# A change to a kernel

A Trainium2 kernel in raw Bass. Each change is traced through the code before it is run; then its result is given, and at the end why.

## The inputs

From the reference program:

~~~python
D_MODEL = 1024
BATCH = 1
SEQ = 1024
DEPTH = 1
DEC_BATCH = 8
DEC_SEQ = 8
PAST_LEN = 2048
PAGE_SIZE = 128
N_Q_HEADS = 8
N_KV_HEADS = 2
HEAD_DIM = 64
WINDOW = 128
ATTN_BLOCK = 128
N_MLSTM_HEADS = 4
MLSTM_HEAD_DIM = 128
MLSTM_CHUNK = 64
N_GROUPS = 4
EXPERTS_PER_GROUP = 8
N_EXPERTS = N_GROUPS * EXPERTS_PER_GROUP
TOP_K = 2
D_EXPERT = 512
MOE_BLOCK = 128
EPS = 1e-6
NEG_INF = -1e30
ATTN_Q_W = N_Q_HEADS * HEAD_DIM
ATTN_KV_W = N_KV_HEADS * HEAD_DIM
MLSTM_W = N_MLSTM_HEADS * MLSTM_HEAD_DIM
SPLITS = [ATTN_Q_W, ATTN_KV_W, ATTN_KV_W, MLSTM_W, MLSTM_W, MLSTM_W, MLSTM_W, N_MLSTM_HEADS, N_MLSTM_HEADS, D_MODEL, D_MODEL]
D_IN_PROJ = sum(SPLITS)
kernel_name = "hybrid_swa_mlstm_hmoe_step"
_drawn_inputs = setup_inputs
def setup_inputs(seed: int = 0) -> dict:
    key = jax.random.key(seed)
    ks = jax.random.split(key, 32)
    f32 = jnp.float32
    L = DEPTH
    H, dm = N_MLSTM_HEADS, MLSTM_HEAD_DIM
    w_buf = min(WINDOW, PAST_LEN)
    def nrm(k, shape, scale):
        return jax.random.normal(k, shape, f32) * scale
    return {
        "x_prompt": nrm(ks[0], (BATCH, SEQ, D_MODEL), 1.0),
        "x_sample": nrm(ks[1], (DEC_BATCH, DEC_SEQ, D_MODEL), 1.0),
        "cache_k": nrm(ks[2], (L, DEC_BATCH, w_buf, N_KV_HEADS, HEAD_DIM), 1.0),
        "cache_v": nrm(ks[3], (L, DEC_BATCH, w_buf, N_KV_HEADS, HEAD_DIM), 1.0),
        "state_C": nrm(ks[4], (L, DEC_BATCH, H, dm, dm), 0.1),
        "state_n": nrm(ks[5], (L, DEC_BATCH, H, dm), 0.1),
        "state_m": nrm(ks[6], (L, DEC_BATCH, H), 1.0),
        "attn_norm_w": 1.0 + nrm(ks[7], (L, D_MODEL), 0.02),
        "w_in": nrm(ks[8], (L, D_MODEL, D_IN_PROJ), D_MODEL ** -0.5),
        "q_norm_w": 1.0 + nrm(ks[9], (L, HEAD_DIM), 0.02),
        "k_norm_w": 1.0 + nrm(ks[10], (L, HEAD_DIM), 0.02),
        "attn_sinks": nrm(ks[11], (L, N_Q_HEADS), 0.5),
        "mlstm_i_bias": nrm(ks[12], (L, H), 0.1),
        "mlstm_f_bias": jnp.linspace(3.0, 6.0, H, dtype=f32)[None] + nrm(ks[13], (L, H), 0.1),
        "mlstm_norm_w": 1.0 + nrm(ks[14], (L, MLSTM_W), 0.02),
        "w_proj_attn": nrm(ks[15], (L, ATTN_Q_W, D_MODEL), ATTN_Q_W ** -0.5),
        "w_proj_mlstm": nrm(ks[16], (L, MLSTM_W, D_MODEL), MLSTM_W ** -0.5),
        "w_out": nrm(ks[17], (L, D_MODEL, D_MODEL), D_MODEL ** -0.5),
        "ffn_norm_w": 1.0 + nrm(ks[18], (L, D_MODEL), 0.02),
        "w_router_group": nrm(ks[19], (L, D_MODEL, N_GROUPS), D_MODEL ** -0.5),
        "b_router_group": nrm(ks[20], (L, N_GROUPS), 0.01),
        "w_router_expert": nrm(ks[21], (L, D_MODEL, N_EXPERTS), D_MODEL ** -0.5),
        "b_router_expert": nrm(ks[22], (L, N_EXPERTS), 0.01),
        "w_gate_e": nrm(ks[23], (L, N_EXPERTS, D_MODEL, D_EXPERT), D_MODEL ** -0.5),
        "w_up_e": nrm(ks[24], (L, N_EXPERTS, D_MODEL, D_EXPERT), D_MODEL ** -0.5),
        "w_down_e": nrm(ks[25], (L, N_EXPERTS, D_EXPERT, D_MODEL), D_EXPERT ** -0.5),
    }
def setup_inputs(seed=0):
    import zlib
    import numpy as np
    out = dict(_drawn_inputs(seed))
    spreads = {}
    factors = {'b_router_expert': 2.808}
    for name, (base, spread) in spreads.items():
        noise = np.random.default_rng([zlib.crc32(name.encode()), seed]).standard_normal(out[name].shape)
        drawn = base * np.exp(spread * noise) if base else spread * noise
        out[name] = jnp.asarray(drawn.astype(out[name].dtype))
    for name, factor in factors.items():
        out[name] = (out[name] * factor).astype(out[name].dtype)
    return out
~~~

## The kernel

This version passes the check below. Parts that the changes do not touch are left out, as marked.

~~~python
from contextlib import ExitStack, contextmanager
from dataclasses import dataclass
from typing import Callable
import concourse.bass as bass
import numpy as np
from concourse import mybir
F32 = mybir.dt.float32
F32R = mybir.dt.float32r
I32 = mybir.dt.int32
BF16 = mybir.dt.bfloat16
U32 = mybir.dt.uint32
ALU = mybir.AluOpType
ACT = mybir.ActivationFunctionType
AX = mybir.AxisListType
P = 128
D = 1024
KD = D // P
TP = 1024
TS = 64
SB, ST = 8, 8
T = TP + TS
NT = TP // P
HQ, HKV, DH = 8, 2, 64
G = HQ // HKV
H, DM = 4, 128
# ... lines 26 to 33 left out
CW = CTOK // NCH
NGT = 2 * D // P
NEG = -1e30
EPS = 1e-6
# ... lines 38 to 49 stand in the diff
PIECE = KD * FE // 2
# ... lines 51 to 59 left out
class Own:
    def __init__(self, eng, sem, base=0):
        self.eng, self.sem, self.base, self.n = eng, sem, base, 0
    def link(self, ins):
        self.n += 1
        ins.then_inc(self.sem, 1)
        self.eng.wait_ge(self.sem, self.base + self.n)
def bc(ap, axis, n):
    shape = list(ap.shape)
    return ap.unsqueeze(axis).broadcast_to(shape[:axis] + [n] + shape[axis:])
# ... lines 70 to 84 left out
def project(nc, a, S):
    with ExitStack() as ctx:
        sem = ctx.enter_context(stage_semaphores(nc, S["left"]))
        sb = lambda n, s, dt=F32: ctx.enter_context(nc.sbuf_tensor(n, s, dt))
        width = (CW + 2 * H, CW)
        room, ring = S["room_at"], 4 * KD * CW
        parts = (("w_ring", F32), ("w_hi", F32R), ("w_lo", F32R))
        w_ring, w_hi, w_lo = ([sb(f"{n}0", [P, KD, width[0]], dt), nc.alloc_sbuf_tensor_at(f"{n}1", [P, KD, CW], dt, offset=room + i * ring)]
                              for i, (n, dt) in enumerate(parts))
        f_hi, f_lo = S["f_hi"], S["f_lo"]
        half = (NT + 1) * CW
# ... lines 96 to 100 left out
        junk = early[:, 0:D]
# ... lines 102 to 107 left out
        wprev, wdiag = sb("wprev", [H, 16]), sb("wprev_diag", [H, 16, H])
# ... lines 109 to 115 stand in the diff
        banks = [S["gate_banks"][:, 512 * b:512 * b + 512] for b in range(3)]
        banks += [ctx.enter_context(nc.psum_tensor(f"pj{b}", [P, 512], F32)) for b in range(3, 8)]
# ... lines 118 to 123 left out
        w_hi_ready, w_lo_ready = ([sem(f"w_{n}_ready{v}") for v in range(2)] for n in ("hi", "lo"))
# ... lines 125 to 133 left out
        rows_dve, rows_exp, wdiag_ready, turned_full, rows_stored = (sem("pj_" + n) for n in ("rows_dve", "rows_exp", "wdiag_ready", "turned_full", "rows_stored"))
# ... lines 135 to 146 left out
        with nc.Block() as block:
# ... lines 148 to 181 left out
            def _(sp):
# ... lines 183 to 208 left out
                empty = [a[f"group_rows{g}"] for g in range(NG)] + [a["first_rows"]]
                sp.wait_ge(zeros_ready, 1)
                for n in range(NCH - 2):
                    sp.wait_ge(w_lo_ready[n % 2], n // 2 + 2 - n % 2)
                    load(n + 2)
# ... lines 214 to 220 stand in the diff
                sp.dma_start(a["row_c"], r_i[:]).then_inc(rows_stored, 16)
                sp.dma_start(a["m_prompt"][0, 0].rearrange("(h o) -> h o", o=1), r_m[:, TP - 1:TP]).then_inc(rows_stored, 16)
                sp.dma_start(a["m_sample"][0].rearrange("b h -> h b"), m_last[:, 8:16]).then_inc(rows_stored, 16)
# ... lines 224 to 233 left out
                sp.wait_ge(rows_stored, 48)
# ... lines 235 to 413 left out
                    dve.tensor_tensor(wdiag[:], bc(wprev[:], 2, H), bc(S["ident"][0:H, 0:H], 1, 16), ALU.mult).then_inc(wdiag_ready, 1)
# ... lines 415 to 486 left out
                            ins = pe.transpose(banks[6 + h][:, k * P:k * P + r], x_tile[t][:r, c:c + P], S["ident"][:r, :r])
# ... lines 488 to 536 left out
    for base, step, cm in ((WIN, -1, 1), (0, 1, -1)):
        own.link(pool.affine_select(out=bias[:], in_=bias[:], pattern=[[0, HQ], [step, 2 * P]], compare_op=ALU.is_ge,
                                    fill=NEG, base=base, channel_multiplier=cm))
    for m, n in ((S["causal"], P), (S["causal_seq"], TS)):
        own.link(pool.memset(m[:n, :], 0.0))
        own.link(pool.affine_select(out=m[:n, :], in_=m[:n, :], pattern=[[1, n]], compare_op=ALU.is_ge, fill=NEG,
                                    base=0, channel_multiplier=-1))
    m = S["causal_seq"][:TS, :].rearrange("s (b t) -> s b t", t=ST)
    own.link(pool.affine_select(out=m, in_=m, pattern=[[-ST, SB], [0, ST]], compare_op=ALU.is_ge, fill=NEG,
                                base=0, channel_multiplier=1))
# ... lines 547 to 555 left out
def mix_prompt(nc, a, S):
    with ExitStack() as ctx:
        sem = ctx.enter_context(stage_semaphores(nc, S["left"]))
        sb = lambda n, s, dt=F32: ctx.enter_context(nc.sbuf_tensor(n, s, dt))
        ps = lambda n, c: ctx.enter_context(nc.psum_tensor(n, [P, c], F32))
        GB, XA, XB, XC = S["gate_banks"], ps("xa", 1024), ps("xb", 1024), ps("xc", 512)
        sb("gate_weights", [P, 4 * KD * P])
        used = S["room_at"]
        def place(name, shape):
            nonlocal used
            used += 4 * int(np.prod(shape[1:]))
            return nc.alloc_sbuf_tensor_at(name, shape, F32, offset=used - 4 * int(np.prod(shape[1:])))
# ... lines 568 to 570 left out
        x_hi, x_lo, mixed = S["x_hi"], S["x_lo"], S["mixed"][:].rearrange("p (k t) -> p k t", k=KD)
# ... lines 572 to 790 left out
                    dve.tensor_tensor(S["hT"][:, :, bass.ds(t * P, P)], XC[:, :].rearrange("p (h t) -> p h t", h=H),
                                      bc(S["mnw"][:], 2, P), ALU.mult).then_inc(s["hT_done"], 1)
# ... lines 793 to 973 left out
def sample_and_merge(nc, a, S, R):
    NK = WIN + TS
    with ExitStack() as ctx:
        sem = ctx.enter_context(stage_semaphores(nc))
        sb = lambda n, s, dt=F32: ctx.enter_context(nc.sbuf_tensor("s_" + n, s, dt))
# ... lines 979 to 982 left out
        base = S["f_lo_at"]
# ... lines 984 to 992 left out
        gi, p_i, cols = sb("row_ids", [P, 4], I32), sb("partition_id", [P, 1], I32), sb("row_cols", [P, 4])
# ... lines 994 to 1008 left out
        TILE = 4 * KD * P
        w_raw = [S["w_proj0"]["raw"], S["w_ring1_raw"]]
        w_lo, w_hi = ([S["w_proj0"][n], at(f"g_w_{n}1", [P, KD, P], dt, S["room_at"] + TILE * (2 + i))]
                      for i, n, dt in ((0, "lo", F32R), (1, "hi", F32R)))
# ... lines 1013 to 1019 left out
        mixed, x_lo, x_hi = S["mixed"][:].rearrange("p (k t) -> p k t", k=KD), S["x_lo"], S["x_hi"]
# ... lines 1021 to 1028 left out
        R.last_gate, R.last_bank = gate[2], MB
# ... lines 1030 to 1214 left out
                    dve.tensor_tensor(x_lo[:, k:k + 4, o:o + n], mixed[:, k:k + 4, o:o + n], x_hi[:, k:k + 4, o:o + n].bitcast(F32), ALU.subtract).then_inc(s["x_lo_ready"], 1)
# ... lines 1216 to 1371 left out
                dve.tensor_tensor(S["hT"][:, :, TP:T], XC[:, 0:256].rearrange("p (h t) -> p h t", h=H), bc(S["mnw"][:], 2, TS), ALU.mult).then_inc(s["hT_ready"], 1)
# ... lines 1373 to 1526 left out
class Room:
    def __init__(self, nc, at, size):
        self.nc, self.at, self.end = nc, at, at + size
    def place(self, name, shape, dt=F32, size=4):
        at = self.at
        self.at += -(-size * int(np.prod(shape[1:])) // 32) * 32
        assert self.at <= self.end, (name, self.at, self.end)
        return self.nc.alloc_sbuf_tensor_at(name, shape, dt, offset=at)
def route(nc, a, S, R, room, banks, sem, first_gate_hi):
    sb = lambda n, s, dt=F32: room.place("r_" + n, s, dt)
    Y, (XT, LG, RK) = banks[0:2], banks[2:]
# ... lines 1538 to 1542 left out
    w_hi, w_lo = R.w_out_hi, R.w_out_lo
    assert m_at + 16 * KD * P == R.w_hi_at + 4 * KD * D + 16 * KD * P
    free = lambda i: S["featT"][:, :, (3 + i) * P + TS:(4 + i) * P + TS]
    square_out, xhT, ffn_w = (free(i) for i in range(3))
    down1 = R.w_out[:, KD // 2:KD, :].rearrange("p k d -> p (k d)")
    junk = down1[:, 2 * KD * P:3 * KD * P]
    xh = [xh_both[:, u * D:(u + 1) * D] for u in range(2)]
    by_k = lambda ap: ap.rearrange("p (k t) -> p k t", k=KD)
    bias = sb("b_router", [P, NG + NE])
    ssq, rs = sb("ssq", [P, 1]), sb("rs", [P, 1])
# ... lines 1553 to 1557 left out
    both, before = sb("both", [P, NT + 1, NE]), sb("before", [P, NT + 2, NE])
# ... lines 1559 to 1562 left out
    NR, MAIN, WOF = NT + 1, NT - 1, 512 - NE
    pick = junk[:, 0:2 * NR * NE].rearrange("p (j t e) -> p j t e", j=2, e=NE)
    rank, home_row, extra, dest = (sb(n, [P, 2 * NR]) for n in ("rank", "home_of", "extra_of", "dest_f"))
    by_choice = lambda ap: ap[:].rearrange("p (j t) -> p j t", j=2)
    hot_at = room.at
    hot_tok = sb("hot_token", [P, 2, NR, NE])
    iota_i = nc.alloc_sbuf_tensor_at("r_iota_i", [P, P], I32, offset=hot_at)
# ... lines 1570 to 1578 stand in the diff
        xt_full xhT_ready lg_full ng_ready gexp_ready dm_ready d_exp_ready tile_done ranks_full s_hot_ready
        pair_done counts_full home_full home_ready idx_ready consts xn_stored weighted_ready weights_full cleared""".split()
    s = {n: sem("r_" + n) for n in names}
    R.weights_known, R.x2_stored, R.y_begun = sem("r_weights_known"), sem("r_x2_stored"), sem("r_y_begun")
    last_scaled, last_joined = sem("r_last_scaled"), sem("r_last_joined")
    R.y_full, R.rows_known, R.last_known = s["y_full"], sem("r_rows_known"), sem("r_last_known")
    R.ordered, order_own, R.facts_known = sem("r_ordered"), sem("r_order_own"), sem("r_facts_known")
    def choices_kept(dve):
        R.order = Own(dve, order_own)
        dve.wait_ge(R.x2_stored, 16 * NR)
        dve.wait_ge(R.y_begun, 16 * NR)
        dve.tensor_copy(R.own_row, dest[:])
        dve.tensor_scalar(R.token, tok[:], -1.0, None, ALU.add).then_inc(R.ordered, 1)
    def places(dve):
        L = R.order.link
# ... lines 1594 to 1605 stand in the diff
        L(dve.tensor_scalar(blk, blk, MAGIC, None, ALU.add))
        dve.tensor_scalar(blk, blk, -MAGIC, None, ALU.add)
# ... lines 1608 to 1614 stand in the diff
        for j in range(2):
            dve.tensor_copy(half(other_pos, j), half(pos, 1 - j))
# ... lines 1617 to 1620 left out
    def facts(dve):
        L, F, OUT = R.order.link, R.fact, float(SKIP)
        high, blk, group, rel, slot, pos, other_pos, other_slot, rel_other, kept, general, early = R.temps
        two = lambda ap: ap.rearrange("p (j t) -> p j t", j=2)
# ... lines 1625 to 1631 stand in the diff
        L(dve.tensor_tensor(linked, high, apart, ALU.is_gt))
# ... lines 1633 to 1653 left out
    R.places, R.facts = places, facts
    R.choices_kept = choices_kept
# ... lines 1656 to 1700 left out
    def on_gpsimd(pool):
# ... lines 1702 to 1709 left out
        c.link(pool.memset(upper[:], 1.0))
# ... lines 1711 to 1718 stand in the diff
        c.link(pool.tensor_copy(limits[:], iota_i[:, 0:NX]))
        c.link(pool.iota(iota_i[:, 0:NT + 1], pattern=[[P, NT + 1]], base=1, channel_multiplier=1))
        c.link(pool.tensor_copy(tok[:], iota_i[:, 0:NT + 1]))
        c.link(pool.affine_select(out=tok[:, NT:NT + 1], in_=tok[:, NT:NT + 1], pattern=[[0, 1]], compare_op=ALU.is_ge,
                                  fill=0.0, base=TS - 1, channel_multiplier=-1))
# ... lines 1724 to 1730 left out
        pool.wait_ge(R.x2_stored, 16 * (NT + 1))
        pool.wait_ge(R.y_begun, 16 * (NT + 1))
# ... lines 1733 to 1779 left out
    def on_vector(dve):
# ... lines 1781 to 1849 left out
        for i, k in enumerate(LATE_K):
            dve.wait_ge(s["w_hi_ready"], i + 1)
# ... lines 1852 to 1858 stand in the diff
            step(t, t % 2, P)
        once = Own(dve, s["dve_once"])
        L = once.link
        def ranks(banks, t0, nt):
            counted = banks[:, 0:nt * NE].rearrange("p (t e) -> p t e", e=NE)
            for j in range(2):
                L(dve.tensor_tensor(pick[:, j, t0:t0 + nt], counted, hot[:, j, t0:t0 + nt], ALU.mult))
# ... lines 1866 to 1873 stand in the diff
            for j in range(2):
                L(dve.tensor_tensor(hot_tok[:, j, t0:t0 + nt], hot[:, j, t0:t0 + nt], bc(tok[:, t0:t0 + nt], 2, NE), ALU.mult))
# ... lines 1876 to 1887 left out
        dve.wait_ge(s["lg_full"], NR)
# ... lines 1889 to 1910 left out
        dve.tensor_tensor(pdm[:], p2[:], p1[:], ALU.subtract).then_inc(s["dm_ready"], 1)
# ... lines 1912 to 1927 left out
        L(dve.reduce_sum(nb[:], over, axis=AX.X))
# ... lines 1929 to 1936 stand in the diff
        L(dve.memset(start[:], 1.0))
# ... lines 1938 to 1944 left out
        L(dve.scalar_tensor_tensor(dest[:], rank[:], SLOTS - 0.5, extra[:], ALU.is_gt, ALU.mult))
        L(dve.tensor_tensor(dest[:], dest[:], rank[:], ALU.add))
# ... lines 1947 to 1953 stand in the diff
                if k in LATE_K:
                    pe.wait_ge(s["w_lo_ready"], n - len(EARLY_K) + 1)
                hi, lo = R.m0_hi[:, k, :], R.m0_lo[:, k, :]
                for half in range(2):
                    cols = slice(512 * half, 512 * half + 512)
# ... lines 1959 to 1962 left out
        def product(t, u, r, half):
            if half == 0:
                pe.wait_ge(s["m_ready"], t + 1)
            cols = slice(512 * half, 512 * half + 512)
            for k in range(KD):
                hi, lo = m_hi[u][:, k, 0:r], m_lo[u][:, k, 0:r]
# ... lines 1969 to 1994 left out
        def count(bank, t0, nt):
            n, tiles = nt * NE, slice(t0, t0 + nt)
            pe.matmul(bank[:, 0:n], upper[:], both[:, tiles].rearrange("p t e -> p (t e)"), start=True, stop=False)
            return pe.matmul(bank[:, 0:n], S["ones"][:], before[:, tiles].rearrange("p t e -> p (t e)"), start=False, stop=True)
# ... lines 1999 to 2005 stand in the diff
            for _ in range(n):
                pe.matmul(LG[:SLOTS, P:4 * P], R.first_hi[:, 0, 0:SLOTS], R.first_hi[:, 0, P:4 * P], start=True, stop=True)
        R.spare_products = spare_products
# ... lines 2009 to 2016 left out
        pe.matmul(XT[:, 2 * NE:3 * NE], S["ones"][:], before[:, NR], start=True, stop=True).then_inc(s["counts_full"], 1)
# ... lines 2018 to 2020 left out
        home_rows(range(MAIN, NR), False, True).then_inc(s["home_full"], 1)
        spare_products(8)
        pe.wait_ge(s["weighted_ready"], 1)
        home_rows(range(NR), True, True, WOF).then_inc(s["weights_full"], 1)
        spare_products(4)
    return Programs(on_sync, on_gpsimd, on_scalar, on_vector, on_tensor)
def load_piece(sp, a, R, e, u, i, j):
    name, half = ("w_gate_e", "w_up_e", "w_down_e")[i], (KD, KD, FE // P)[i] // 2
# ... lines 2029 to 2031 left out
def load_expert(sp, a, R, e, u, parts=(0, 1, 2)):
    for i in parts:
# ... lines 2034 to 2043 stand in the diff
    def place(name, shape, dt=F32):
        nonlocal used
# ... lines 2046 to 2054 stand in the diff
        nonlocal used
# ... lines 2056 to 2060 left out
    iota_i = nc.alloc_sbuf_tensor_at("e_iota_i", [P, SLOTS], I32, offset=at)
    cmp = nc.alloc_sbuf_tensor_at("e_compared", [1, NX, NE], BF16, offset=at)
    bx = nc.alloc_sbuf_tensor_at("e_block_expert_f", [1, NX], F32, offset=at + 2 * NX * NE)
    row = spare("iota_row", [P, SLOTS], BF16, 2)
    table, fields = R.table, R.fields
# ... lines 2066 to 2069 left out
    rows_stored, y_stored, s_stored = [sem(f"e_rows_stored{g}") for g in range(NG)], sem("e_y_stored"), sem("e_s_stored")
    first_rows_stored, first_loaded = [sem(f"e_first_rows_stored{b}") for b in range(NG)], sem("e_first_loaded")
    first_rest_loaded = [sem(f"e_first_rest_loaded{b}") for b in range(NG)]
    hi_ready, lo_ready, done = ([sem(f"e_{n}_{i}") for i in ("gate", "up", "down")] for n in ("w_hi_ready", "w_lo_ready", "done"))
    def raw(i, u, j):
        half = (KD, KD, KF)[i] // 2
        return R.w[u][i][:, half * j:half * j + half, :]
    def lo(i, u, j):
        return low[u][i][:, PIECE * j:PIECE * (j + 1)].rearrange("p (k c) -> p k c", k=(KD, KD, KF)[i] // 2)
    def hi(i, step, j):
# ... lines 2080 to 2087 left out
    def rest_before(tt):
# ... lines 2089 to 2095 stand in the diff
            for j in range(2):
# ... lines 2097 to 2125 left out
    def on_gpsimd(pool):
        group_rows, first_rows, ys = [a[f"group_rows{g}"] for g in range(NG)], a["first_rows"], a["y_sample"].rearrange("b t d -> (b t) d")
        at = lambda ap: bass.IndirectOffsetOnAxis(ap=ap, axis=0)
        def get(to, table, index, rows):
            return pool.indirect_dma_start(to, None, table, at(index), bounds_check=rows - 1, oob_is_err=False)
# ... lines 2131 to 2151 left out
        def out(b):
# ... lines 2153 to 2158 left out
            if b < NE - NG:
                put(rows_at(b), column(b, OWN_ROW), group_rows[b % NG], GROUP).then_inc(rows_stored[b % NG], 16)
# ... lines 2161 to 2165 left out
        def rest(b):
            pool.wait_ge(rows_stored[b % NG], 16 * (b // NG))
            if b < 2 * NG:
                pool.wait_ge(first_rows_stored[b - NG], 16)
# ... lines 2170 to 2172 left out
            get(yb[rows_at(b)][:], group_rows[b % NG], column(b, OTHER_ROW), GROUP).then_inc(rest_loaded[rows_at(b)], 16)
# ... lines 2174 to 2177 left out
        def residual(b):
            pool.wait_ge(rest_loaded[rows_at(b)], rest_count(b) - 16)
# ... lines 2180 to 2187 stand in the diff
                for j in range(2):
                    n = j * NR + t
                    pool.indirect_dma_start(a["slot_info"], at(R.info_at[:r, n:n + 1]), R.info[:r, n, :].bitcast(F32), None).then_inc(s["info_stored"], 16)
        pool.wait_ge(R.x2_stored, 16 * NR)
        pool.tensor_copy(R.first_at[:], R.token_of[:, 0:2 * NG]).then_inc(s["first_ready"], 1)
# ... lines 2193 to 2197 left out
        pool.tensor_copy(row[:], iota_i[:]).then_inc(s["row_ready"], 1)
# ... lines 2199 to 2241 left out
        y_at, sample_at, first_at, y_before, sample_before = ([fields[u][:, n - Y_ROW:n - Y_ROW + 1] for u in range(2)]
                                                              for n in (Y_ROW, SAMPLE_ROW, FIRST_ROW, Y_BEFORE, SAMPLE_BEFORE))
        pool.tensor_copy(fields[1][:], table[:, (FIRST_GENERAL - 1) * INFO + Y_ROW:(FIRST_GENERAL - 1) * INFO + X_ROW]).then_inc(s["fields_ready"], 1)
        pool.wait_ge(s["fields_ready"], 1)
        with pool.Fori(FIRST_GENERAL // 2, more + 1) as tt:
            for u in range(2):
                b = 2 * tt + u
                rows_landed(b - 2)
                pool.tensor_copy(fields[u][:], table[:, bass.ds(b * INFO + Y_ROW, X_ROW - Y_ROW)]).then_inc(s["fields_ready"], 1)
# ... lines 2251 to 2257 stand in the diff
                pool.sem_inc(s["idx_seen"], 1)
                get(xb[u][:], a["xh2"], idx[u][:, 0:1], T).then_inc(xb_loaded[u], 16)
                pool.wait_ge(first_loaded, 16 * (b - FIRST_GENERAL + 1))
# ... lines 2261 to 2263 left out
                get(yb[2 + u][:], a["y_prompt"][0], y_before[u], TP).then_inc(rest_loaded[2 + u], 16)
                pool.wait_ge(rest_loaded[2 + u], rest_before(tt) + 16)
                pool.sem_inc(s["idx_seen"], 1)
                get(yb[2 + u][:], ys, sample_before[u], TS).then_inc(rest_loaded[2 + u], 16)
        rows_out(2 * more + 1, 1)
    R.first_hi, R.first_hi_ready = hi(GATE, 0, 0), hi_ready[GATE]
    def first_gate_hi(act):
        for j in range(2):
            act.wait_ge(R.w_loaded[0][GATE][j], 16)
            act.copy(hi(GATE, 0, j), raw(GATE, 0, j)).then_inc(hi_ready[GATE], 1)
    def on_scalar(act):
        def split(i, b, u, tt, j, step, last):
            act.wait_ge(R.w_loaded[u][i][j], 16 * tt + 16)
            if last is not None:
# ... lines 2278 to 2295 stand in the diff
            split(GATE, b, u, tt, 1, u, None if first else (DOWN, b - 2))
# ... lines 2297 to 2310 left out
        step(1, 1, 0, 0, first=True)
# ... lines 2312 to 2321 left out
    def on_vector(dve):
        def split(i, b, u, j, step):
# ... lines 2324 to 2344 stand in the diff
            summed(b, v, rest_loaded[v], 32 * q)
# ... lines 2346 to 2373 left out
        L = own.link
# ... lines 2375 to 2409 left out
    def on_tensor(pe):
        def turn(b, u, tt, first=False):
            pe.wait_ge(xb_loaded[u], 16 * tt + 16)
# ... lines 2413 to 2420 stand in the diff
                pe.wait_ge(s["x_lo_ready"], b + 1)
            pe.wait_ge(lo_ready[i], 2 * b + j + 1)
# ... lines 2423 to 2436 stand in the diff
            if not first:
                pe.wait_ge(s["y_out"], b)
            for j in range(2):
                pe.wait_ge(lo_ready[DOWN], 2 * b + j + 1)
                w_hi, w_lo = hi(DOWN, step, j), lo(DOWN, u, j)
                for n in range(KF // 2):
# ... lines 2443 to 2451 stand in the diff
            turn_hidden(b - 1)
# ... lines 2453 to 2472 left out
        step(2 * more, 0, more, more)
# ... lines 2474 to 2483 stand in the diff
    with ExitStack() as ctx:
        sem = ctx.enter_context(stage_semaphores(nc))
# ... lines 2486 to 2515 left out
OUTS = [("y_prompt", (1, TP, D)), ("y_sample", (SB, ST, D)), ("k_prompt", (1, 1, WIN, HKV, DH)),
        ("v_prompt", (1, 1, WIN, HKV, DH)), ("C_prompt", (1, 1, H, DM, DM)), ("n_prompt", (1, 1, H, DM)),
# ... lines 2518 to 2524 stand in the diff
    def alloc(ctx, name, shape, dt=F32):
        return ctx.enter_context(nc.sbuf_tensor(name, shape, dt))
# ... lines 2527 to 2529 left out
    with ExitStack() as ctx:
        ctx.enter_context(nc.allow_non_contiguous_dma(reason="small vectors and edge columns"))
        S = {"ident": alloc(ctx, "ident", [P, P]), "ones": alloc(ctx, "ones", [P, P]),
             "minus_half": alloc(ctx, "minus_half", [P, 16]), "eps": alloc(ctx, "eps", [P, 16]),
             "placed": placed, "left": []}
# ... lines 2535 to 2541 left out
        S["x_hi"], S["x_lo"] = (nc.alloc_sbuf_tensor_at(f"mixed_{n}", [P, KD, T], F32R, offset=at) for n, at in (("hi", S["featT_at"]), ("lo", mixed_at)))
        S["w_proj0"] = {}
        R = Routing()
# ... lines 2545 to 2548 left out
        R.merged0 = nc.alloc_sbuf_tensor_at("merged0", [P, 5, KD, P], F32, offset=S["room_at"] + 16 * D)
        R.w_out = nc.alloc_sbuf_tensor_at("w_out", [P, KD, D], F32, offset=f_lo_at)
        R.spare_at = f_lo_at + 4 * KD * D
        R.w_out_loaded = [nc.alloc_semaphore(name=f"w_out_loaded{k}") for k in range(KD)]
        for i, name in enumerate(("attnT", "hT")):
            S[name] = mixed[:, 4 * i * T:4 * (i + 1) * T].rearrange("p (k t) -> p k t", k=4)
        with ExitStack() as mixers:
# ... lines 2556 to 2572 left out
            R.w_out_hi, R.w_out_lo = (nc.alloc_sbuf_tensor_at(f"w_out_{n}", [P, KD, D], F32R, offset=o) for n, o in (("hi", R.w_hi_at), ("lo", f_lo_at)))
            at = R.w_hi_at + 4 * KD * D + 16 * KD * P
            R.m0_hi, R.m0_lo = (nc.alloc_sbuf_tensor_at(f"first_merged_{n}", [P, KD, P], F32R, offset=at + 4 * KD * P * i) for i, n in ((1, "hi"), (0, "lo")))
# ... lines 2576 to 2590 stand in the diff
            tensor = nc.alloc_sbuf_tensor_at(name, shape, dt, offset=after)
            after += -(-4 * int(np.prod(shape[1:])) // 32) * 32
            assert after <= S["room_at"] + 4 * (NT + 1) * D
            return tensor
        n = 2 * (NT + 1)
        R.own_row, R.token = behind("own_row", [P, n])[:], behind("token", [P, NT + 1])[:]
        R.temps = [behind(f"fact_temp{i}", [P, n])[:] for i in range(12)]
# ... lines 2598 to 2607 stand in the diff
        assert gate_at == R.w_hi_at
        R.w = [[mixed[:, i * half:(i + 1) * half].rearrange("p (k c) -> p k c", k=KD) for i in range(2)],
               [w_gate, w_up]]
        R.w_at = [[mixed_at, mixed_at + 4 * half, w_out_at], [gate_at, up_at, w_out_at + 4 * half]]
        for u in range(2):
            R.w[u].append(R.w_out[:, u * KD // 2:(u + 1) * KD // 2, :])
        R.w_loaded = [[[nc.alloc_semaphore(name=f"w_loaded{u}{i}{j}") for j in range(2)] for i in range(3)] for u in range(2)]
# ... lines 2615 to 2630 left out
~~~

## The check

Each version is built for the chip and then run in the instruction-level simulator with its race detector on. The run must end, and the outputs must be finite and agree with the reference within bounds. A version can fail by a data race, a semaphore race, a deadlock, NaN or inf, wrong values, a read of memory that it has not written, or a refusal by the build. The simulator fills memory that was never written with NaN and refuses most reads of bytes that still belong to an earlier tile.

## Change 1, to the kernel above

~~~diff
--- before.py
+++ after.py
@@ -38,12 +38,12 @@
 NG, EPG = 4, 8
 NE = NG * EPG
 FE = 512
-SLOTS = 96
+SLOTS, LANES, KEPT = 96, 4, 3
 MAXB = NE + (2 * T) // SLOTS
 AHEAD = 3
 SPLIT_AT = NE - 2
 SKIP = 16384
-GROUP = EPG * SLOTS
+GROUP = EPG * P
 FIRST_GENERAL, RING_END = NE - 2, NE - 4
 OTHER_ROW, X2_ROW, OWN_ROW, Y_ROW, SAMPLE_ROW, FIRST_ROW, Y_BEFORE, SAMPLE_BEFORE, X_ROW, WEIGHT = range(10)
 INFO = 10
@@ -109,7 +109,7 @@
         m_prev, b_last, d_last, m_last = (sb(n, [H, 16]) for n in ("m_prev", "b_last", "d_last", "m_last"))
         ib, fb, m0 = sb("i_bias", [H, 1]), sb("f_bias", [H, 1]), sb("m0", [H, SB])
         dist = sb("dist", [P, 2 * P], I32)
-        zeros, nobody = sb("zeros", [SLOTS, D // 2]), sb("nobody", [SLOTS, INFO], U32)
+        zeros, nobody = sb("zeros", [P, D // 2]), sb("nobody", [P, INFO], U32)
         tile0 = S["first_proj_tile"]
         x_tile = [stage[t // 3].rearrange("p t c -> p (t c)")[:, t % 3 * D:(t % 3 + 1) * D] for t in range(6)]
         x_tile += x_own + [gates[:, 0:D]]
@@ -214,7 +214,7 @@
                     store(n)
                     if 0 < n <= len(empty):
                         for half in range(2):
-                            view = empty[n - 1].rearrange("(b s) d -> s b d", s=SLOTS)[:, :, half * D // 2:(half + 1) * D // 2]
+                            view = empty[n - 1].rearrange("(b s) d -> s b d", s=P)[:, :, half * D // 2:(half + 1) * D // 2]
                             sp.dma_start(view, bc(zeros[:], 1, view.shape[1])).then_inc(spare_filled, 16)
                 sp.dma_start(a["slot_info"].rearrange("(s b) c -> s b c", b=MAXB), bc(nobody[:].bitcast(F32), 1, MAXB)).then_inc(spare_filled, 16)
                 sp.wait_ge(rows_dve, 1)
@@ -1570,9 +1570,9 @@
     lg2, ge2 = sb("lg_pair", [P, 2, NG + NE]), sb("g_exp_pair", [P, 2, NG])
     p1, p2, png, pdm, pgs, pgh, pw = (sb("pair_" + n, [P, 2]) for n in ("m1", "m2", "neg_gmax", "m2_m1", "g_sum", "pick", "sum"))
     pghot, pem, psc = sb("pair_g_hot", [P, 2, NG]), sb("pair_masked", [P, 2, NE]), sb("pair_scored", [P, 2, NE])
-    tok, home_f = sb("token_ids", [P, NT + 1]), sb("home_f", [SLOTS, NE])
-    row = sb("iota_row", [P, SLOTS])
-    s_hot = down1[:, 0:2 * (NT + 1) * SLOTS].rearrange("p (i s) -> p i s", s=SLOTS)
+    tok, home_f = sb("token_ids", [P, NT + 1]), sb("home_f", [P, NE])
+    row = sb("rank_of_slot", [P, P])
+    s_hot = down1[:, 0:2 * (NT + 1) * P].rearrange("p (i s) -> p i s", s=P)
     over = junk[:, 0:NE * NX].rearrange("p (e k) -> p e k", k=NX)
     x_loaded = [sem(f"r_x_loaded{t}") for t in range(NT + 1)]
     names = """small_loaded m_hi_ready m_ready w_hi_ready w_lo_ready y_full x2_ready ssq_ready rs_ready pool_own dve_own dve_once xh_ready
@@ -1594,12 +1594,13 @@
         dve.wait_ge(R.ordered, 1)
         own_row = R.own_row
         high, blk, group, rel, slot, pos, other_pos, other_slot, rel_other, kept, general, early = R.temps
+        by16, by8, by48 = R.more_temps[0:3]
         half = lambda ap, j: ap[:, j * NR:(j + 1) * NR]
         two = lambda ap: ap.rearrange("p (j t) -> p j t", j=2)
         MAGIC, HOME = 1.5 * 2.0 ** 23, float(NE * SLOTS)
         for j in range(2):
             dve.tensor_tensor(half(high, j), half(own_row, j), half(own_row, 1 - j), ALU.is_gt)
-        dve.tensor_scalar(group, own_row, 1.0 / GROUP, 0.5 / GROUP - 0.5, ALU.mult, ALU.add)
+        dve.tensor_scalar(group, own_row, 1.0 / (EPG * SLOTS), 0.5 / (EPG * SLOTS) - 0.5, ALU.mult, ALU.add)
         dve.tensor_scalar(blk, own_row, 1.0 / SLOTS, 0.5 / SLOTS - 0.5, ALU.mult, ALU.add)
         L(dve.tensor_scalar(kept, own_row, HOME, None, ALU.is_lt))
         dve.tensor_scalar(group, group, MAGIC, None, ALU.add)
@@ -1608,7 +1609,20 @@
         L(dve.tensor_scalar(group, group, -MAGIC, float(NG), ALU.add, ALU.min))
         dve.tensor_scalar(pos, blk, float(NG - 1), None, ALU.mult)
         dve.scalar_tensor_tensor(slot, blk, -float(SLOTS), own_row, ALU.mult, ALU.add)
-        L(dve.scalar_tensor_tensor(rel, group, -float(GROUP), own_row, ALU.mult, ALU.add))
+        L(dve.scalar_tensor_tensor(rel, group, -float(EPG), blk, ALU.mult, ALU.add))
+        for ap, n in ((by16, SLOTS // 6), (by8, SLOTS // 12)):
+            dve.tensor_scalar(ap, slot, 1.0 / n, 0.5 / n - 0.5, ALU.mult, ALU.add)
+        L(dve.tensor_scalar(by48, slot, 2.0 / SLOTS, 1.0 / SLOTS - 0.5, ALU.mult, ALU.add))
+        for ap in (by16, by8):
+            dve.tensor_scalar(ap, ap, MAGIC, None, ALU.add)
+        L(dve.tensor_scalar(by48, by48, MAGIC, None, ALU.add))
+        for ap, n in ((by16, -127.0), (by8, 32.0)):
+            dve.tensor_scalar(ap, ap, -MAGIC, n, ALU.add, ALU.mult)
+        L(dve.tensor_scalar(by48, by48, -MAGIC, 29.0, ALU.add, ALU.mult))
+        dve.tensor_tensor(by16, by16, by8, ALU.add)
+        L(dve.scalar_tensor_tensor(by48, slot, 4.0, by48, ALU.mult, ALU.add))
+        L(dve.tensor_tensor(slot, by16, by48, ALU.add))
+        dve.scalar_tensor_tensor(rel, rel, float(P), slot, ALU.mult, ALU.add)
         L(dve.scalar_tensor_tensor(pos, group, -float(NE - 1), pos, ALU.mult, ALU.add))
         L(dve.tensor_tensor(pos, pos, kept, ALU.mult))
         L(dve.tensor_tensor(pos, pos, blk, ALU.add))
@@ -1625,7 +1639,7 @@
         apart, linked, y_out, first, y_in, x2_off = R.more_temps
         dve.tensor_tensor(apart, pos, other_pos, ALU.max)
         dve.tensor_scalar(early, other_pos, NG - 0.5, None, ALU.is_lt)
-        L(dve.scalar_tensor_tensor(first, other_pos, float(SLOTS), other_slot, ALU.mult, ALU.add))
+        L(dve.scalar_tensor_tensor(first, other_pos, float(P), other_slot, ALU.mult, ALU.add))
         L(dve.tensor_scalar(apart, apart, FIRST_GENERAL - 0.5, None, ALU.is_gt))
         L(dve.tensor_tensor(early, early, general, ALU.mult))
         dve.tensor_tensor(y_out, high, apart, ALU.max)
@@ -1711,8 +1725,9 @@
         c.link(pool.affine_select(out=upper[:], in_=upper[:], pattern=[[1, P]], compare_op=ALU.is_gt, fill=0.0, base=0, channel_multiplier=-1))
         c.link(pool.iota(iota_i[:], pattern=[[-1, P]], base=NE, channel_multiplier=0))
         c.link(pool.tensor_copy(rev[:], iota_i[:, 0:NE]))
-        c.link(pool.iota(iota_i[:], pattern=[[1, P]], base=0, channel_multiplier=0))
-        c.link(pool.tensor_copy(row[:], iota_i[:, 0:SLOTS]))
+        c.link(pool.iota(iota_i[:], pattern=[[SLOTS // 12, 2], [SLOTS // 2, 2], [1, SLOTS // 12], [SLOTS // 6, LANES]], base=0, channel_multiplier=0))
+        c.link(pool.tensor_copy(row[:], iota_i[:]))
+        c.link(pool.memset(row[:].rearrange("p (q i) -> p q i", i=LANES)[:, :, KEPT:], -1.0))
         c.link(pool.iota(iota_i[:, 0:NE], pattern=[[SLOTS, NE]], base=0, channel_multiplier=0))
         c.link(pool.tensor_copy(home[:], iota_i[:, 0:NE]))
         c.link(pool.iota(iota_i[:, 0:NX], pattern=[[SLOTS, NX]], base=SLOTS, channel_multiplier=0))
@@ -1852,7 +1867,7 @@
             dve.tensor_tensor(w_lo[:, k, :], w_out[:, k, :], w_hi[:, k, :].bitcast(F32), ALU.subtract).then_inc(s["w_lo_ready"], 1)
         stationary(1)
         dve.wait_ge(s["small_loaded"], 16 * 5)
-        dve.wait_ge(s["consts"], 13)
+        dve.wait_ge(s["consts"], 14)
         residual(0, 0, P)
         turned(0, 0, P)
         for t in range(1, NT):
@@ -1866,8 +1881,8 @@
             L(dve.reduce_sum(by_choice(rank)[:, :, t0:t0 + nt], pick[:, :, t0:t0 + nt], axis=AX.X))
         def one_hots(t0, nt):
             for j in range(2):
-                ins = dve.tensor_tensor(s_hot[:, j * NR + t0:j * NR + t0 + nt], bc(by_choice(rank)[:, j, t0:t0 + nt], 2, SLOTS),
-                                        bc(row[:, 0:SLOTS], 1, nt), ALU.is_equal)
+                ins = dve.tensor_tensor(s_hot[:, j * NR + t0:j * NR + t0 + nt], bc(by_choice(rank)[:, j, t0:t0 + nt], 2, P),
+                                        bc(row[:], 1, nt), ALU.is_equal)
                 L(ins)
             dve.sem_inc(s["s_hot_ready"], 1)
         def tokens(t0, nt):
@@ -1929,8 +1944,8 @@
         dve.wait_ge(s["home_full"], 1)
         by_group = lambda ap: ap.rearrange("s (g e) -> s e g", g=NG)
         by_place = lambda ap: ap.rearrange("s (e g) -> s e g", g=NG)
-        L(dve.tensor_scalar(by_place(home_f[:]), by_group(Y[1][:SLOTS, 0:NE]), 0.5, SKIP + 1.0, ALU.is_lt, ALU.mult))
-        dve.scalar_tensor_tensor(by_place(R.token_of[:, 0:NE]), by_group(Y[1][:SLOTS, 0:NE]), -1.0, by_place(home_f[:]), ALU.add, ALU.add).then_inc(s["home_ready"], 1)
+        L(dve.tensor_scalar(by_place(home_f[:]), by_group(Y[1][:, 0:NE]), 0.5, SKIP + 1.0, ALU.is_lt, ALU.mult))
+        dve.scalar_tensor_tensor(by_place(R.token_of[:, 0:NE]), by_group(Y[1][:, 0:NE]), -1.0, by_place(home_f[:]), ALU.add, ALU.add).then_inc(s["home_ready"], 1)
         for j in range(2):
             ins = dve.tensor_tensor(hot_tok[:, j], hot[:, j], bc(R.weight[:, :, j], 2, NE), ALU.mult)
         ins.then_inc(s["weighted_ready"], 1)
@@ -1947,7 +1962,7 @@
         L(dve.tensor_tensor(dest[:], dest[:], home_row[:], ALU.add))
         dve.tensor_copy(R.dest[:], dest[:]).then_inc(R.rows_known, 1)
         dve.wait_ge(s["weights_full"], 1)
-        dve.tensor_copy(by_place(R.weight_of[:, 0:NE]), by_group(Y[1][:SLOTS, WOF:WOF + NE])).then_inc(R.weights_known, 1)
+        dve.tensor_copy(by_place(R.weight_of[:, 0:NE]), by_group(Y[1][:, WOF:WOF + NE])).then_inc(R.weights_known, 1)
     def on_tensor(pe):
         def first_product():
             for n, k in enumerate(EARLY_K + LATE_K):
@@ -1999,7 +2014,7 @@
         def home_rows(tiles, first, last, o=0):
             for t in tiles:
                 for j in range(2):
-                    ins = pe.matmul(Y[1][:SLOTS, o:o + NE], s_hot[:, j * NR + t, :], hot_tok[:, j, t, :],
+                    ins = pe.matmul(Y[1][:, o:o + NE], s_hot[:, j * NR + t, :], hot_tok[:, j, t, :],
                                     start=(first and t == 0 and j == 0), stop=(last and t == NT and j == 1))
             return ins
         def spare_products(n):
@@ -2034,10 +2049,10 @@
         for j in range(2):
             load_piece(sp, a, R, e, u, i, j)
 def experts(nc, a, S, R, room, banks, sem):
-    C, KF = KD * SLOTS, FE // P
+    C, KF = KD * P, FE // P
     X, HT, Up, Y, Gt = banks[0], banks[1][:, 0:512], banks[1][:, 512:1024], banks[2], banks[3:]
     ring = [room.place(f"e_w_hi{n}", [P, PIECE], F32R) for n in range(4)]
-    h_hi, h_lo = (room.place(f"e_hT_{n}", [P, KF, SLOTS], F32R) for n in ("hi", "lo"))
+    h_hi, h_lo = R.hT
     idx = R.idx
     GATE, UP, DOWN = range(3)
     used = 0
@@ -2046,9 +2061,9 @@
         used += 4 * int(np.prod(shape[1:]))
         assert used <= 4 * KD * T
         return nc.alloc_sbuf_tensor_at("e_" + name, shape, dt, offset=S["featT_at"] + used - 4 * int(np.prod(shape[1:])))
-    xb, yb, used = R.xb, R.yb, 4 * 4 * D
-    x_hi, x_lo = ([place(f"x_{n}{u}", [P, KD, SLOTS], F32R) for u in range(2)] for n in ("hi", "lo"))
-    silu, h = place("silu", [SLOTS, FE]), place("h", [SLOTS, FE])
+    xb, yb, used = R.xb, R.yb, 2 * 4 * D
+    x_hi, x_lo = ([place(f"x_{n}{u}", [P, KD, P], F32R) for u in range(2)] for n in ("hi", "lo"))
+    silu, h = place("silu", [P, FE]), place("h", [P, FE])
     low = [[nc.alloc_sbuf_tensor_at(f"e_w_lo{u}{i}", [P, PIECE * 2], F32R, offset=R.w_at[u][i]) for i in range(3)] for u in range(2)]
     NR, NX = NT + 1, MAXB - NE
     def spare(name, shape, dt, size):
@@ -2089,7 +2104,10 @@
         return 32 * tt - 8 * NE
     def expert_at(b):
         return EPG * (b % NG) + b // NG
-    x_psum = X[:, :].rearrange("p (h c) -> p h c", h=2)[:, :, 0:C // 2]
+    def lanes(ap, every):
+        return ap.rearrange("p (n i) -> p n i", i=LANES)[:, :, 0:LANES if every else KEPT]
+    def x_split_of(tile, every):
+        return lanes(tile.rearrange("p k t -> p (k t)"), every)
     def on_sync(sp):
         first = NE - AHEAD
         def again(i, b, u, e):
@@ -2180,8 +2198,8 @@
             get(yb[rows_at(b)][:], a["x2d"], column(b, X2_ROW), T).then_inc(rest_loaded[rows_at(b)], 16)
         def first_out(b):
             pool.wait_ge(s["y_out"], b + 1)
-            pool.dma_start(group_rows[b][0:SLOTS, :], yb[b][:]).then_inc(rows_stored[b], 16)
-            pool.dma_start(first_rows[b * SLOTS:(b + 1) * SLOTS, :], yb[b][:]).then_inc(first_rows_stored[b], 16)
+            pool.dma_start(group_rows[b][0:P, :], yb[b][:]).then_inc(rows_stored[b], 16)
+            pool.dma_start(first_rows[b * P:(b + 1) * P, :], yb[b][:]).then_inc(first_rows_stored[b], 16)
         def info_rows(tiles):
             for t in tiles:
                 r = tile_rows(t)
@@ -2251,7 +2269,7 @@
                 pool.tensor_copy(idx[u][:], R.token_of[:, bass.ds(b + 2, 1)]).then_inc(s["idx_ready"], 1)
                 pool.wait_ge(s["fields_ready"], b - FIRST_GENERAL + 2)
                 pool.sem_inc(s["idx_seen"], 1)
-                get(yb[2 + u][:], first_rows, first_at[u], NG * SLOTS).then_inc(first_loaded, 16)
+                get(yb[2 + u][:], first_rows, first_at[u], NG * P).then_inc(first_loaded, 16)
                 pool.wait_ge(s["xT_full"], b + 1)
                 pool.sem_inc(s["idx_seen"], 1)
                 pool.wait_ge(s["idx_ready"], b - FIRST_GENERAL + 1)
@@ -2278,18 +2296,22 @@
                 act.wait_ge(done[last[0]], 2 * last[1] + j + 1)
             act.copy(hi(i, step, j), raw(i, u, j)).then_inc(hi_ready[i], 1)
         def x_split(b, u):
+            every = isinstance(b, int) and b < 2
             act.wait_ge(s["xT_full"], b + 1)
-            act.copy(x_hi[u][:].rearrange("p (h k) t -> p h (k t)", h=2), x_psum).then_inc(s["x_hi_ready"], 1)
+            act.copy(x_split_of(x_hi[u][:], every), lanes(X[:, 0:C], every)).then_inc(s["x_hi_ready"], 1)
         def h_split(b, first=False):
             act.wait_ge(s["hT_full"], b + 1)
             if not first:
                 act.wait_ge(done[DOWN], 2 * b)
-            act.copy(h_hi[:].rearrange("p k t -> p (k t)"), HT[:, 0:KF * SLOTS]).then_inc(s["h_hi_ready"], 1)
+            else:
+                act.wait_ge(R.x2_stored, 16 * NR)
+                act.wait_ge(R.y_begun, 16 * NR)
+            act.copy(x_split_of(h_hi[:], first), lanes(HT[:, 0:KF * P], first)).then_inc(s["h_hi_ready"], 1)
         def activate(b, u, first=False):
             act.wait_ge(done[GATE], 2 * b + 2)
             if not first:
                 act.wait_ge(s["h_ready"], b)
-            act.activation(silu[:], Gt[u][:SLOTS, :], ACT.Silu).then_inc(s["silu_ready"], 1)
+            act.activation(silu[:], Gt[u][:, :], ACT.Silu).then_inc(s["silu_ready"], 1)
         def step(b, u, tt, before, first=False, end=False):
             p = b - 1
             split(GATE, b, u, tt, 0, u, None if first else (DOWN, b - 2))
@@ -2324,21 +2346,23 @@
             dve.wait_ge(hi_ready[i], 2 * b + j + 1)
             dve.tensor_tensor(lo(i, u, j), raw(i, u, j), hi(i, step, j).bitcast(F32), ALU.subtract).then_inc(lo_ready[i], 1)
         def x_split(b, u):
+            every = isinstance(b, int) and b < 2
             dve.wait_ge(s["x_hi_ready"], b + 1)
-            dve.tensor_tensor(x_lo[u][:].rearrange("p (h k) t -> p h (k t)", h=2), x_psum,
-                              x_hi[u][:].rearrange("p (h k) t -> p h (k t)", h=2).bitcast(F32), ALU.subtract).then_inc(s["x_lo_ready"], 1)
+            dve.tensor_tensor(x_split_of(x_lo[u][:], every), lanes(X[:, 0:C], every),
+                              x_split_of(x_hi[u][:], every).bitcast(F32), ALU.subtract).then_inc(s["x_lo_ready"], 1)
         def h_split(b):
+            every = isinstance(b, int) and b == 0
             dve.wait_ge(s["h_hi_ready"], b + 1)
-            dve.tensor_tensor(h_lo[:].rearrange("p k t -> p (k t)"), HT[:, 0:KF * SLOTS],
-                              h_hi[:].rearrange("p k t -> p (k t)").bitcast(F32), ALU.subtract).then_inc(s["h_lo_ready"], 1)
+            dve.tensor_tensor(x_split_of(h_lo[:], every), lanes(HT[:, 0:KF * P], every),
+                              x_split_of(h_hi[:], every).bitcast(F32), ALU.subtract).then_inc(s["h_lo_ready"], 1)
         def hidden(b):
             dve.wait_ge(s["silu_ready"], b + 1)
             dve.wait_ge(done[UP], 2 * b + 2)
-            dve.tensor_tensor(h[:], silu[:], Up[:SLOTS, :], ALU.mult).then_inc(s["h_ready"], 1)
+            dve.tensor_tensor(h[:], silu[:], Up[:, :], ALU.mult).then_inc(s["h_ready"], 1)
         def summed(b, n, loaded, count):
             dve.wait_ge(done[DOWN], 2 * b + 2)
             dve.wait_ge(loaded, count)
-            dve.scalar_tensor_tensor(yb[n][:], Y[:SLOTS, :], R.weight_of[:, bass.ds(b, 1)], yb[n][:], ALU.mult, ALU.add).then_inc(s["y_out"], 1)
+            dve.scalar_tensor_tensor(yb[n][:], Y[:, :], R.weight_of[:, bass.ds(b, 1)], yb[n][:], ALU.mult, ALU.add).then_inc(s["y_out"], 1)
         def summed_first(b):
             summed(b, b, first_rest_loaded[b], 16)
         def summed_in_ring(b, v, q):
@@ -2413,8 +2437,8 @@
             if not first:
                 pe.wait_ge(s["x_lo_ready"], b)
             for k in range(KD):
-                o = 512 * (k // 4) + SLOTS * (k % 4)
-                ins = pe.transpose(X[:, o:o + SLOTS], xb[u][:, k:D:KD], S["ident"][:SLOTS, :SLOTS])
+                o = P * k
+                ins = pe.transpose(X[:, o:o + P], xb[u][:, k:D:KD], S["ident"][:])
             ins.then_inc(s["xT_full"], 1)
         def hidden(i, b, u, j, bank):
             if i == GATE and j == 0:
@@ -2423,14 +2447,14 @@
             w_hi, w_lo = hi(i, u, j), lo(i, u, j)
             for n in range(KD // 2):
                 k = KD // 2 * j + n
-                pe.matmul(bank[:SLOTS, :], x_hi[u][:, k, :], w_hi[:, n, :], start=(k == 0), stop=False)
-                pe.matmul(bank[:SLOTS, :], x_hi[u][:, k, :], w_lo[:, n, :], start=False, stop=False)
-                ins = pe.matmul(bank[:SLOTS, :], x_lo[u][:, k, :], w_hi[:, n, :], start=False, stop=(k == KD - 1))
+                pe.matmul(bank[:], x_hi[u][:, k, :], w_hi[:, n, :], start=(k == 0), stop=False)
+                pe.matmul(bank[:], x_hi[u][:, k, :], w_lo[:, n, :], start=False, stop=False)
+                ins = pe.matmul(bank[:], x_lo[u][:, k, :], w_hi[:, n, :], start=False, stop=(k == KD - 1))
             ins.then_inc(done[i], 1)
         def turn_hidden(b):
             pe.wait_ge(s["h_ready"], b + 1)
             for f in range(KF):
-                ins = pe.transpose(HT[:, f * SLOTS:(f + 1) * SLOTS], h[:, f:FE:KF], S["ident"][:SLOTS, :SLOTS])
+                ins = pe.transpose(HT[:, f * P:(f + 1) * P], h[:, f:FE:KF], S["ident"][:])
             ins.then_inc(s["hT_full"], 1)
         def down(b, u, step, first=False):
             pe.wait_ge(s["h_lo_ready"], b + 1)
@@ -2443,9 +2467,9 @@
                     f = KF // 2 * j + n
                     for half in range(2):
                         cols = slice(512 * half, 512 * half + 512)
-                        pe.matmul(Y[:SLOTS, cols], h_hi[:, f, :], w_hi[:, n, cols], start=(f == 0), stop=False)
-                        pe.matmul(Y[:SLOTS, cols], h_hi[:, f, :], w_lo[:, n, cols], start=False, stop=False)
-                        ins = pe.matmul(Y[:SLOTS, cols], h_lo[:, f, :], w_hi[:, n, cols], start=False, stop=(f == KF - 1))
+                        pe.matmul(Y[:, cols], h_hi[:, f, :], w_hi[:, n, cols], start=(f == 0), stop=False)
+                        pe.matmul(Y[:, cols], h_hi[:, f, :], w_lo[:, n, cols], start=False, stop=False)
+                        ins = pe.matmul(Y[:, cols], h_lo[:, f, :], w_hi[:, n, cols], start=False, stop=(f == KF - 1))
                 ins.then_inc(done[DOWN], 1)
         def step(b, u, tt, next_tt, first=False):
             hidden(GATE, b, u, 0, Gt[u])
@@ -2474,10 +2498,10 @@
         step(2 * more + 1, 1, more, None)
         wide_x = x_hi[1][:].rearrange("p k t -> p (k t)")[:, 0:4 * SLOTS]
         for _ in range(5):
-            pe.matmul(Gt[0][:SLOTS, 0:4 * SLOTS], x_hi[1][:, 0, :], wide_x, start=True, stop=True)
+            pe.matmul(Gt[0][:, 0:4 * SLOTS], x_hi[1][:, 0, :], wide_x, start=True, stop=True)
         turn_hidden(2 * more + 1)
         for _ in range(5):
-            pe.matmul(Gt[0][:SLOTS, 0:4 * SLOTS], x_hi[1][:, 0, :], wide_x, start=True, stop=True)
+            pe.matmul(Gt[0][:, 0:4 * SLOTS], x_hi[1][:, 0, :], wide_x, start=True, stop=True)
         down(2 * more + 1, 1, 1)
     return first_gate_hi, Programs(on_sync, on_gpsimd, on_scalar, on_vector, on_tensor)
 def route_and_experts(nc, a, S, R):
@@ -2518,7 +2542,7 @@
         ("m_prompt", (1, 1, H)), ("k_sample", (1, SB, WIN, HKV, DH)), ("v_sample", (1, SB, WIN, HKV, DH)),
         ("C_sample", (1, SB, H, DM, DM)), ("n_sample", (1, SB, H, DM)), ("m_sample", (1, SB, H))]
 SCRATCH = [("proj", (T, CTOK)), ("gates", (NGT, P, T)), ("xh2", (T, D)), ("x2d", (T, D)),
-           *((f"group_rows{g}", (EPG * SLOTS, D)) for g in range(NG)), ("first_rows", (NG * SLOTS, D)), ("slot_info", (SLOTS * MAXB, INFO)), ("row_c", (H, T))]
+           *((f"group_rows{g}", (GROUP, D)) for g in range(NG)), ("first_rows", (NG * P, D)), ("slot_info", (P * MAXB, INFO)), ("row_c", (H, T))]
 class Routing:
     pass
 def build(nc, a):
@@ -2576,15 +2600,14 @@
             sample_and_merge(nc, a, S, R)
         R.weight = alloc(ctx, "token_weights", [P, NT + 1, 2])
         R.dest = alloc(ctx, "token_rows", [P, 2 * (NT + 1)], I32)
-        R.token_of = alloc(ctx, "token_of_slot", [SLOTS, MAXB + 2], I32)
-        R.weight_of = alloc(ctx, "weight_of_slot", [SLOTS, MAXB])
+        R.token_of = alloc(ctx, "token_of_slot", [P, MAXB + 2], I32)
+        R.weight_of = alloc(ctx, "weight_of_slot", [P, MAXB])
         R.block_expert = alloc(ctx, "block_expert", [1, MAXB - NE + AHEAD], I32)
         R.last_block = alloc(ctx, "last_block", [1, 1], I32)
         R.incl = alloc(ctx, "extra_blocks_before", [1, NE])
-        R.idx = [alloc(ctx, f"idx{u}", [SLOTS, 1], U32) for u in range(2)]
-        R.xb = [nc.alloc_sbuf_tensor_at(f"x_rows{u}", [SLOTS, D], F32, offset=S["featT_at"] + 4 * D * u) for u in range(2)]
+        R.idx = [alloc(ctx, f"idx{u}", [P, 1], U32) for u in range(2)]
+        R.xb = [nc.alloc_sbuf_tensor_at(f"x_rows{u}", [P, D], F32, offset=S["featT_at"] + 4 * D * u) for u in range(2)]
         R.xb_loaded = [nc.alloc_semaphore(name=f"x_rows_loaded{u}") for u in range(2)]
-        R.yb = [nc.alloc_sbuf_tensor_at(f"y_rows{u}", [SLOTS, D], F32, offset=S["featT_at"] + 4 * D * (2 + u)) for u in range(2)]
         after = S["room_at"]
         def behind(name, shape, dt=F32):
             nonlocal after
@@ -2598,10 +2621,11 @@
         R.more_temps = [behind(f"fact_more{i}", [P, n])[:] for i in range(6)]
         R.fact, R.info = behind("facts", [P, n, INFO]), behind("slot_facts", [P, n, INFO], U32)
         R.info_at = behind("info_at", [P, n], U32)[:]
-        R.table = behind("slot_table", [SLOTS, MAXB * INFO], U32)
-        R.fields = [behind(f"slot_fields{u}", [SLOTS, X_ROW - Y_ROW], U32) for u in range(2)]
-        R.first_at = behind("first_at", [SLOTS, 2 * NG], U32)
-        R.yb += [behind(f"y_rows{n}", [SLOTS, D]) for n in range(2, NG)]
+        R.table = behind("slot_table", [P, MAXB * INFO], U32)
+        R.fields = [behind(f"slot_fields{u}", [P, X_ROW - Y_ROW], U32) for u in range(2)]
+        R.first_at = behind("first_at", [P, 2 * NG], U32)
+        R.yb = [behind(f"y_rows{n}", [P, D]) for n in range(NG)]
+        R.hT = [behind(f"e_hT_{n}", [P, FE // P, P], F32R) for n in ("hi", "lo")]
         w_out_at = f_lo_at
         half = KD * FE
         (w_gate, gate_at), (w_up, up_at) = (placed(ctx, n, [P, KD, FE]) for n in ("w_gate1", "w_up1"))
~~~

### Trace

1. Hunks in order.
- Constants: `LANES, KEPT = 4, 3`; `GROUP` 768 → 1024.
- `zeros`, `nobody`: 128 partitions; `view` is cut by P.
- `home_f` [P, NE], `row` [P, P], and `s_hot` = `down1[:, 0:2 * (NT + 1) * P]`.
- `places`: lane arithmetic in `by16, by8, by48`; `rel` counted in blocks of P. `facts`: `first` uses P.
- Pool constants: 4-dim iota, copy, memset of every fourth lane; `consts` wait 13 → 14.
- `one_hots`, `home_f`, `token_of`, `weight_of`, `home_rows`: 128 lanes.
- `experts`: `C` 1024, `h_hi`/`h_lo` from `R.hT`, `featT` packing starts at 2*4*D, strided lane splits, two new waits in `h_split`.
- First rows, gathers, activation, products and transposes at P lanes.
- Scratch shapes; `R.yb` and `R.hT` placed by `behind`.

2. Is the lane map a bijection, and does `places` invert it? Position p = 64a + 32b + 4c + i holds 8a + 48b + c + 16i. With i in 0..2, the values cover 0..95 once; i = 3 becomes -1. Inverse: by16 = 3b+i, by8 = a+6b+2i, c = slot-8*by8. Then p = 32*by8 - 127*by16 + 29*b + 4*slot, the four coefficients in the code. Slot 95: by16 = 5, by8 = 11, b = 1, giving 352-635+29+380 = 126. Row side: a=1, b=1, c=7, i=2 gives 64+32+28+2 = 126. Both sides agree.

3. Does the rounding hold? (slot+0.5)/n - 0.5 lies strictly within half of the floor, so adding and removing MAGIC yields the floor. For 48, `2.0 / SLOTS` and `1.0 / SLOTS - 0.5` are the same form.

4. Are the new DVE steps ordered? The page on VectorE warns that a same-engine read after write needs a wait. `slot` is followed by linked `rel` before `by16` reads it. Each by16/by8 pair is followed by a linked `by48`. `slot` is rewritten only after linked `by48` has read it, and that rewrite is linked before `rel` reads it. No pair is bare.

5. Does `consts` reach 14? One `c.link` is added (the memset) and none is removed, so the count rises by one and the DVE wait matches. The iota has four free dims totalling 2*2*8*4 = 128, as `iota_i[:]` has. Whether the builder minds a 4-dim pattern on a flat output is not shown, and the Trainium skill does not say.

6. Space behind `room_at`: 96+64 = 160; 12 temps 1152 → 1312; 6 more 576 → 1888; facts and info 1472 → 3360; info_at 96 → 3456; table 2176 → 5632; fields 64 → 5696; first_at 32 → 5728; four yb 16384 → 22112; hT 4096 → 26208. The limit is 4*9*1024 = 36864. `featT`, up to `silu` and `h`: 8192 + 16384 + 4096 = 28672 of 34816. Both fit.

7. May `h_hi` be written in its new place? ACT at first use waits `R.x2_stored` and `R.y_begun` at 16*NR, and DVE's `h_lo` follows `h_hi_ready`. The move of yb[0] and yb[1] depends on waits partly left out; `pool.wait_ge(R.x2_stored, ...)` and `pool.wait_ge(R.y_begun, ...)` are printed in the route's pool program.

8. Idle lanes: `x_hi`, `x_lo` are filled whole for b = 0 and 1, both u, and h at b = 0. Later kept-only writes leave finite old values. X columns P*k: k = 3 ends at 511 and k = 4 starts at 512, so no transpose crosses a bank. HT takes exactly 512 columns and stops where Up begins.

9. `s_hot` against its neighbours in `down1`. `down1` has 4*1024 = 4096 columns. Before, `s_hot` used 2*9*96 = 1728. Now it uses 2*9*128 = 2304, columns 0..2303. `junk = down1[:, 2 * KD * P:3 * KD * P]` is columns 2048..3071. They share columns 2048..2303. Which rows of `s_hot`? Index 16 is 2048..2175 and index 17 is 2176..2303; with `j * NR + t` and NR = 9, these are j = 1, t = 7 and t = 8.

10. What lives in junk? `pick = junk[:, 0:2 * NR * NE]`, 576 columns, 2048..2623. `over = junk[:, 0:NE * NX]`: MAXB = 32 + 2176//96 = 54, NX = 22, so 704 columns, 2048..2751. `over` covers both shared one-hots whole.

11. Does `pick` do harm? `ranks` links its products and its `reduce_sum` before the one-hots of the same tiles. Main tiles 0..6 reach index 15 at most, ending at column 2047. If the tail's ranks come before its one-hots, as data flow demands, what `ranks` wrote in `pick` is spent by then. This use of `pick`, in `ranks`, is harmless.

12. Does `over` do harm? On DVE, `L(dve.reduce_sum(nb[:], over, axis=AX.X))` stands directly before `dve.wait_ge(s["home_full"], 1)`. On PE, `home_rows(range(MAIN, NR), False, True).then_inc(s["home_full"], 1)` reads tiles 7 and 8 for both j, so `s_hot[16]` and `s_hot[17]` must have been made before that DVE wait, or DVE would wait for ever. The line writing `over` and the tail call of `one_hots` are left out, but few orders are possible. With the one-hots between the write of `over` and the sum, they would destroy `over`. After the sum there is no room before the wait. So `one_hots` comes first, and `over` then overwrites indices 16 and 17.

13. Could PE have finished reading by then? The semaphore announcing the tail reads is `home_full`, and DVE waits for it only after the sum. `counts_full` is incremented by the product issued before the tail `home_rows`, so meeting it says nothing about those reads. DVE's write of `over` in 2048..2303 and PE's weight loads from the same bytes are unordered.

14. Even a lucky order does not save it. After `weighted_ready`, `home_rows(range(NR), True, True, WOF)` reads `s_hot` 16 and 17 again, when they hold comparison flags of `over` in place of one-hots. Weights of the second choice for tiles 7 and 8 would go to wrong lanes, giving wrong finite values. In the passing version 1728 < 2048 kept the regions apart.

15. Weighing: lane arithmetic, spaces and waits close. The enlarged `s_hot` runs 256 columns into `junk`; the `over` write meets PE's reads with nothing between them, and later reads would be wrong on any schedule. The race comes first in time, and the detector is on. The forecast is a data race in SBUF, with wrong values behind it.

Verdict before the run: it fails with a data race (chance of passing: 4 in 100).

### Result

The version failed with a data race.

~~~text
RaceCondition: Single-core race (core 0)
WRITE(w_out_58) without proper synchronization with prior op READ(w_out_58) which is PE instruction #4806, but this WRITE is only synchronized with PE instructions through #4794.
Prior Instruction I-9888 :  PE Matmult out=[dt.float32@y_h_up_set:[[1024, 128], [1, 32]]] in=[dt.float32@r_hot_token_6383_set+512:[[576, 128], [1, 32]], dt.float32@w_out_58_set+6144:[[8192, 128], [1, 128]]] start_tensor_calc=False stop_tensor_calc=False tile_size=(128, 128) tile_position=(0, 0) 
Current Instruction I-8795 : DVE TensorTensor out=[dt.float32@w_out_58_set+6144:[[8192, 128], [1, 352]]] in=[dt.float32@xt_ey_set+64:[[1024, 128], [1, 32], [0, 11]], dt.float32@r_block_limits_6378_set:[[11, 128], [0, 32], [1, 11]]] op=AluOpType.is_gt  update:S[r_dve_once]++1
~~~

## Trying a fix

Steps 9, 12 and 13 found it: `w_out_58` column 6144 is `down1` column 2048; DVE I-8795 writes `over`, 352 columns (`NX` is 11, not step 10's 22), while PE #4806 reads `s_hot[16]`. DVE knows PE only through #4794. `junk` must begin behind `s_hot`.

~~~diff
--- before.py
+++ after.py
@@ -1546,5 +1546,5 @@
     square_out, xhT, ffn_w = (free(i) for i in range(3))
     down1 = R.w_out[:, KD // 2:KD, :].rearrange("p k d -> p (k d)")
-    junk = down1[:, 2 * KD * P:3 * KD * P]
+    junk = down1[:, 2 * (NT + 1) * P:3 * KD * P]
     xh = [xh_both[:, u * D:(u + 1) * D] for u in range(2)]
     by_k = lambda ap: ap.rearrange("p (k t) -> p k t", k=KD)
~~~

`junk` now covers columns 2304..3071, so `s_hot`, ending at 2303, keeps its one-hots until the weight products have read them. `pick` takes 576 of its 768 columns and `over` 352; later uses of either are moved too. The remaining risks are a left-out user wanting more than 768 columns, a left-out load into `down1` that does not wait for the last reads of `s_hot`, and a second fault in the lane layout that the race hid. Chance of passing: 77 in 100.

The patched version passed the check.

The run confirms that a `junk` starting at column 2304 removes the race and that nothing else fails the check; the patched version was not run on a chip. The patch cures the fault: `s_hot` and `junk` no longer share bytes, and no wait is added. It gives up 256 of `junk`'s 1024 columns and leaves the lane layout whole. The run does not show that `pick` had to move too; moving `over` alone was not tried.

## Why change 1 failed

The rule is the message's: a write must be synchronised with the earlier read of the same bytes. Before the change no wait was needed between these two, because `s_hot` ended at column 1727 and `junk` began at 2048.

A chip could be harmed too: the Trainium skill's overview calls unsynchronised access by independent engines a real hazard.

The trace in hindsight. The verdict was right. Steps 9, 12 and 13 decided it.

Step 10 is false in "NX = 22, so 704 columns, 2048..2751": the message shows `r_block_limits` with 11 columns and a write of 352, so `over` spans 2048..2399. It still covers both shared rows. The 22 is the `NX` of `experts`.

Step 12 inferred the place of the tail one-hots and of the `over` write, which stand in left-out lines; the message settles that the write is not ordered after the read. Step 11's order for `pick` also rested on unseen lines, and the patched version, which moves `pick` too, does not test it. Step 14's wrong weights follow from the printed code and step 12's order, but no run shows them.

To carry over. When a buffer carved out of a shared tensor is widened, recompute its end against the start of every other carved view, and for each overlap find what orders the last read of one before the first write of the other.
